# A change to a kernel

A Trainium2 kernel in raw Bass. Each change is traced through the code before it is run; then its result is given, and at the end why.

## The inputs

From the reference program:

~~~python
D_MODEL = 1024
BATCH = 1
SEQ = 256
DEPTH = 2
HEAD_DIM = 64
NSA_HEADS = 6
NSA_KV_GROUPS = 2
NSA_REP = NSA_HEADS // NSA_KV_GROUPS
N_BRANCH = 3
CMP_LEN = 32
CMP_STRIDE = 16
CMP_HIDDEN = 2 * HEAD_DIM
SEL_BLOCK = 64
SEL_TOP_N = 16
WINDOW = 512
NSA_Q_BLOCK = 32
MLA_HEADS = 5
MLA_Q_RANK = 256
MLA_KV_RANK = 128
MLA_NOPE_DIM = 64
MLA_ROPE_DIM = 32
MLA_V_DIM = 64
ATTN_Q_BLOCK = 128
RET_HEADS = 5
RET_CHUNK = 128
ROPE_THETA = 500000.0
PARTIAL_ROPE_DIM = HEAD_DIM // 4
RET_THETA = 10000.0
D_FF = 4 * D_MODEL
NORM_EPS = 1e-6
NEG_INF = -1e30
FORCE_SCORE = 1e9
NSA_Q_W = NSA_HEADS * HEAD_DIM
NSA_KV_W = NSA_KV_GROUPS * HEAD_DIM
NSA_GATE_W = NSA_HEADS * N_BRANCH
MLA_OUT_W = MLA_HEADS * MLA_V_DIM
RET_W = RET_HEADS * HEAD_DIM
MIX_WIDTH = NSA_Q_W + MLA_OUT_W + RET_W
IN_SIZES = (NSA_Q_W, NSA_KV_W, NSA_KV_W, NSA_KV_W, NSA_KV_W, NSA_KV_W, NSA_KV_W, NSA_GATE_W,
            MLA_Q_RANK, MLA_KV_RANK, MLA_ROPE_DIM, RET_W, RET_W, RET_W, RET_W)
CONV_K = 3
def setup_inputs(seed=0):
    out = dict(first_inputs(seed))
    for name, value in second_inputs(seed + 1).items():
        if name != "x":
            out[name + "_2"] = value
    return out
def setup_inputs(seed=0):
    import zlib
    import numpy as np
    out = dict(_drawn_inputs(seed))
    spreads = {}
    factors = {'cmp_pos_k': 8.0,
     'mla_q_norm': 8.0,
     'mla_kv_norm': 8.0,
     'ret_gn_gain': 6.011,
     'pool_scale_2': 3.314,
     'q_norm_w_2': 8.0,
     'k_norm_w_2': 8.0}
    for name, (base, spread) in spreads.items():
        noise = np.random.default_rng([zlib.crc32(name.encode()), seed]).standard_normal(out[name].shape)
        drawn = base * np.exp(spread * noise) if base else spread * noise
        out[name] = __import__('jax').numpy.asarray(drawn.astype(out[name].dtype))
    for name, factor in factors.items():
        out[name] = (out[name] * factor).astype(out[name].dtype)
    return out
~~~

## The kernel

This version passes the check below. Parts that the changes do not touch are left out, as marked.

~~~python
import concourse.bass as bass
from concourse import mybir
from contextlib import ExitStack
import numpy as np
F32 = mybir.dt.float32
I32 = mybir.dt.int32
F32R = mybir.dt.float32r
ALU = mybir.AluOpType
ACT = mybir.ActivationFunctionType
AX = mybir.AxisListType
P = 128
D = 1024
S = 256
TT = S // P
KC = D // P
LAYERS = 2
HD = 64
NSA_HEADS, REP, N_BRANCH = 6, 3, 3
CMP_LEN, CMP_STRIDE = 32, 16
N_CMP = (S - CMP_LEN) // CMP_STRIDE + 1
NP16 = 16
MLA_HEADS, MLA_Q, MLA_PE = 5, 96, 32
RET_HEADS = 5
D_FF1 = 4096
F1 = D_FF1 // P
ATTN_HEADS = 8
# ... lines 27 to 31 left out
GELU_C = 0.7978845608028654
# ... lines 33 to 42 left out
VS, VW, GT, RV, RG = 0, 128, 256, 274, 594
# ... lines 44 to 67 left out
    kind, j = tiles[t]
    n = 2 * j + half if isinstance(j, int) else None
    if kind in ("tm", "v"):
        return f"{kind}{j}{TT - 1}"
    if kind in ("cmpk", "cmpv"):
# ... lines 73 to 75 left out
    if kind in ("wout", "up", "gate", "mix"):
# ... lines 77 to 89 left out
HEADS1 = [("slc", h) for h in range(NSA_HEADS)] + [("win", h) for h in range(NSA_HEADS)] \
    + [("mla", h) for h in range(MLA_HEADS)]
NH1, NH2 = len(HEADS1), ATTN_HEADS
def down_steps(kf):
    out = []
    for n in range(KC):
        for k in range(kf):
            if (n * kf + k) % 8 == 7 and k < kf - 1:
# ... lines 98 to 103 stand in the diff
        out.append(u)
        if i >= 1 and UNITS1[i - 1] in ROPED1:
            out.append("rot_" + UNITS1[i - 1])
    out += ["ssq", "ssk"]
    for j in range(4):
        for t in range(TT):
# ... lines 110 to 135 stand in the diff
def order2():
    out = ["ss1"]
    for b in range(len(UNITS2) + 3):
        if b < 8:
            out.append(UNITS2[b])
        if 1 <= b < 9:
# ... lines 142 to 155 left out
class Turns:
    def __init__(self, names, full, drained):
        self.names, self.base, self.free_base = names, full, drained
        self.at = {n: i for i, n in enumerate(names)}
# ... lines 160 to 163 left out
    def bank(self, name):
        return self.turn[name] % BANKS
    def full(self, name, layer):
        return layer * self.total + (self.base + self.at[name] + 1)
# ... lines 168 to 170 left out
    def drained(self, name, layer):
        return self.free(name, layer) + 1
    def after(self, layers):
        return self.base + layers * self.total, [f + layers * u for f, u in zip(self.free_base, self.uses)]
A1 = Turns(order1(), 0, [1] * BANKS)
AF = Turns(["ssf"], *A1.after(LAYERS))
A2 = Turns(order2(), *AF.after(1))
CONSTS = {}
def _place(table, items):
    at = 0
# ... lines 181 to 192 left out
UQ, UKV, W2K, W2V = 0, 960, 1600, 1728
def constants():
    c = np.zeros((P, N_CONST), np.float32)
    def put(name, a):
        at, w = CONSTS[name]
# ... lines 198 to 235 left out
    win = np.array([[2, 8], [4, 16]])
# ... lines 237 to 239 left out
def trn_kernel(nc, consts, vec1, vec2, once, pos, xin, stream, out):
    ctx = ExitStack()
    with ctx:
        def sb(name, shape, dt=F32):
            return ctx.enter_context(nc.sbuf_tensor(name, shape, dt))
        def bank(name):
            return ctx.enter_context(nc.psum_tensor(name, [P, 512], F32))
# ... lines 247 to 262 left out
        BIG = 24 * S
        WORK = F1 * S * 2 - BIG
        region_at = nc.sbuf_base
        region = sb("region", [P, F1 * S * 2])
# ... lines 267 to 269 left out
        big = region[:, 0:BIG].rearrange("p (c s) -> p c s", s=S)
# ... lines 271 to 294 left out
        rope1 = piece(11, S)
        tokm = piece(TT, TM1)
        qm = piece(MLA_HEADS, S)
        km = piece(MLA_HEADS, S)
        vm = piece(TT, 320)
        hid = piece(2, 32)
        gel = piece(3, 64)
        kcT = piece(NP16)
        grep = piece(2, 96)
        vbd = piece(384)
        pc = piece(192)
        pcT = piece(S)
        cst12 = piece(3, 12)
        gate = piece(TT, 18)
# ... lines 309 to 341 left out
        decayed = [flat(sq_h[:, 0:4, :])[:, 640:1024], flat(big[:, 6:8, :])[:, 0:384]]
        gn_squares = flat(sq_h[:, 0:3, :])[:, 0:640]
        ada_p = [big[:, 8 + 4 * j:12 + 4 * j, :].rearrange("p c s -> p (c s)") for j in range(2)]
        sq2 = big[:, 8:16, :]
        raw = big[:, 0:16, :]
        mixed = big[:, 16:24, :].rearrange("p a s -> p (a s)").rearrange("p (t f) -> p t f", t=TT)
# ... lines 348 to 354 stand in the diff
        ps_o = bank("ps_o")
        def C(name, rows=P):
            at, w = CONSTS[name]
            return cst[0:rows, at:at + w]
        def V1(name, i=None):
            at, w = VEC1[name]
            return v1[:, at:at + w] if i is None else v1[:, at + i:at + i + 1]
        def V2(name, i=None):
            at, w = VEC2[name]
# ... lines 364 to 368 left out
        acc_full = sem("acc_full")
        acc_drained = [sem(f"acc_drained{i}") for i in range(BANKS)]
# ... lines 371 to 390 left out
        rope_ready = sem("rope_ready")
        lat_ready = sem("lat_ready")
# ... lines 393 to 395 left out
        ge = sem("ge")
        hid_ready = sem("hid_ready")
        gel_ready = sem("gel_ready")
        grep_ready = sem("grep_ready")
        km_ready = sem("km_ready")
        kcT_ready = sem("kcT_ready")
        vbd_ready = sem("vbd_ready")
        csub = sem("csub")
        cexp = sem("cexp")
        pc_ready = sem("pc_ready")
        gexp = sem("gexp")
        gate_ready = sem("gate_ready")
        rw_ready = sem("rw_ready")
# ... lines 409 to 416 left out
        o_full, o_drained = sem("o_full"), sem("o_drained")
# ... lines 418 to 436 left out
        def ret_q(hh):
            return (slice(64 * (hh % 2), 64 * (hh % 2) + 64), 5 + hh // 2) if hh < 4 else (slice(0, 64), 9)
        def ret_k(hh):
            return (slice(64 * (hh % 2), 64 * (hh % 2) + 64), 7 + hh // 2) if hh < 4 else (slice(0, 64), 10)
        def head1(i):
# ... lines 442 to 444 left out
            rows, r = q_nsa(hh)
# ... lines 446 to 467 left out
        def ro_(hh):
            return ro_all(0).rearrange("p (t f) -> p t f", t=TT)[:, :, 64 * hh:64 * hh + 64]
        def rgx_():
            return ro_all(1).rearrange("p (t f) -> p t f", t=TT)
# ... lines 472 to 510 left out
        def _(pe):
# ... lines 512 to 518 left out
            def open_acc(name):
                tn = state["turns"]
                assert tn.turn[name] == state["next"], name
                state["next"] += 1
                pe.wait_ge(acc_drained[tn.bank(name)], tn.free(name, state["layer"]))
                return acc[tn.bank(name)]
            def tile(kind, j):
                t = state["tiles"].index((kind, j))
                slot = t % RING
                n = len([u for u in range(len(state["tiles"])) if u % RING == slot])
                pe.wait_ge(got[slot], state["layer"] * (16 * n) + 16 * (state["visits"][slot] + t // RING + 1))
                return ring[:, slot, :]
# ... lines 531 to 583 left out
            def rotate(name, m, src, rows=slice(0, P)):
                a = open_acc("rot_" + name)
                pe.matmul(a[rows, 0:S], m, src, start=True, stop=True).then_inc(acc_full, 1)
            def drained(name):
                tn = state["turns"]
                pe.wait_ge(acc_drained[tn.bank(name)], tn.drained(name, state["layer"]))
            def attention(head, n, base, filler):
                L = state["layer"]
                for i in range(n + 2):
# ... lines 593 to 605 left out
                    if i >= 2:
# ... lines 607 to 609 left out
                        pe.wait_ge(o_drained, L * n + (base + j + 1))
# ... lines 611 to 615 left out
            pe.sem_inc(s_drained, 2)
            pe.sem_inc(pt_copied, 1)
            pe.sem_inc(o_drained, 1)
            hs = lambda c: (hH[:, c, :], hL[:, c, :])
            with pe.Fori(0, LAYERS) as L:
                enter(A1, L, TILES1, [0] * RING, SU1, 0)
                sum_squares("ss1", L * 8)
                def rot1(u):
                    drained(u)
# ... lines 625 to 634 left out
                a = open_acc("ssq")
                pe.matmul(a[:, 0:S], C("ones"), latsq3[:, 0, :], start=True, stop=False)
                pe.matmul(a[:, 0:S], C("ones"), latsq3[:, 1, :], start=False, stop=True).then_inc(acc_full, 1)
                pe.wait_ge(latsq, L * 3 + 3)
                a = open_acc("ssk")
# ... lines 640 to 646 stand in the diff
                    for m in range(16):
# ... lines 648 to 689 stand in the diff
                            rows = slice(64 * g, 64 * g + 64)
                            at = 48 * t + 16 * r
# ... lines 692 to 728 stand in the diff
                    for t in range(TT):
                        last = pe.transpose(a[:, t * P:(t + 1) * P], mixed[:, t, c * P:(c + 1) * P], C("ident"))
                    last.then_inc(acc_full, 1)
                for c in range(KC):
                    drained(f"mt{c}")
# ... lines 734 to 741 left out
            with pe.Fori(0, LAYERS) as L:
                enter(A2, L, TILES2, VISITS2, SU2, LO2)
                sum_squares("ss1", L * 8 + Q2)
                for b in range(len(UNITS2) + 3):
                    if b < 8:
                        project(UNITS2[b], hs, H2 if b == 0 else None)
                    if 1 <= b < 9:
                        pe.wait_ge(raw2_sq, L * 8 + b)
                        a = open_acc("ss_" + UNITS2[b - 1])
                        pe.matmul(a[:, 0:S], C("half"), sq2[:, b - 1, :], start=True, stop=True).then_inc(acc_full, 1)
# ... lines 752 to 799 left out
        def _(act):
# ... lines 801 to 812 left out
            def link(ins):
                own[0] += 1
                ins.then_inc(act_step, 1)
                act.wait_ge(act_step, own[0])
# ... lines 817 to 819 left out
            def full(tn, name, L):
                act.wait_ge(acc_full, tn.full(name, L))
                return psum_of(tn, name)
            def take(tn, name, L, dst, rows=slice(0, P), n=S, func=ACT.Copy, **kw):
                a = full(tn, name, L)
                act.activation(dst, a[rows, 0:n], func, **kw).then_inc(acc_drained[tn.bank(name)], 1)
# ... lines 826 to 867 left out
            def attention(n, base, L, extra):
                for i in range(n + 1):
                    if i < n:
                        act.wait_ge(nmax_ready, L * n + (base + i + 1))
                        act.activation(pr[:, i % 2, 0:P], sm[:, i % 2, 0:P], ACT.Exp,
                                       bias=nmax[:, i, 0:1], accum_out=psumv[:, i, 0:1])
                        act.activation(pr[:, i % 2, P:3 * P], sm[:, i % 2, P:3 * P], ACT.Exp,
                                       bias=nmax[:, i, 1:2], accum_out=psumv[:, i, 1:2]).then_inc(p_ready, 1)
                    if i >= 1:
                        act.wait_ge(pt_full, L * n + (base + i))
                        act.activation(prT[:, (i - 1) % 2, :], ps_t[:, 0:3 * P], ACT.Copy).then_inc(pt_copied, 1)
                    extra(i)
            with act.Fori(0, LAYERS) as L:
# ... lines 881 to 886 left out
                for i, u in enumerate(UNITS1):
                    take(A1, u, L, raw[:, i, :])
                    if u in ("cq0", "cq1", "ckv"):
                        k = ("cq0", "cq1", "ckv").index(u)
                        act.wait_ge(acc_drained[A1.bank(u)], A1.drained(u, L))
                        act.activation(latsq3[:, k, :], raw[:, i, :], ACT.Square).then_inc(latsq, 1)
                    feed(i + 1 + SPLIT)
                estimate(A1, "ssq", L, 0)
                estimate(A1, "ssk", L, 1)
                for j in range(4):
                    for t in range(TT):
                        take(A1, f"tm{j}{t}", L, tokm[:, t, 256 * j:256 * j + TM_W[j]], n=TM_W[j])
# ... lines 899 to 933 stand in the diff
                    ada(i)
                attention(NH1, 0, L, behind)
                ada(NH1 + 1)
                feed(24 + SPLIT)
                ada(NH1 + 2)
                for c in range(KC):
                    a = full(A1, f"mt{c}", L)
                    act.activation(hH[:, c, :], a[:, 0:S], ACT.Copy).then_inc(tH_ready, 1)
                out_and_norm(24, L * (2 * KC), A1, L)
                round_h(L * (2 * KC) + KC)
                for n in range(F1):
# ... lines 945 to 948 left out
                    act.wait_ge(acc_drained[A1.bank(f"up{n}")], A1.drained(f"up{n}", L))
# ... lines 950 to 1017 left out
        def _(dve):
            own = [0]
            def link(ins):
                own[0] += 1
                ins.then_inc(dve_step, 1)
                dve.wait_ge(dve_step, own[0])
# ... lines 1024 to 1027 left out
            TTN, TSC, STT = nc.vector.tensor_tensor, nc.vector.tensor_scalar, nc.vector.scalar_tensor_tensor
# ... lines 1029 to 1054 left out
            def full(tn, name, L):
                dve.wait_ge(acc_full, tn.full(name, L))
                return psum_of(tn, name)
# ... lines 1058 to 1098 left out
            def rope(tn, name, L, src, tab, outs, signal, rows=slice(0, P)):
                turn_of_rope[0] ^= 1
                tc, ts = tcs[:, turn_of_rope[0], :], tss[:, turn_of_rope[0], :]
                TTN(tc[rows, :], src, trig[rows, 0, tab, :], ALU.mult)
                a = full(tn, "rot_" + name, L)
                TTN(ts[rows, :], a[rows, 0:S], trig[rows, 1, tab, :], ALU.mult)\
                    .then_inc(acc_drained[tn.bank("rot_" + name)], 1)
                dve.wait_ge(acc_drained[tn.bank("rot_" + name)], tn.drained("rot_" + name, L))
                for dst, part in outs:
                    last = TTN(dst, tc[part, :], ts[part, :], ALU.add)
                last.then_inc(signal, 1)
# ... lines 1110 to 1118 left out
            with dve.Fori(0, LAYERS) as L:
# ... lines 1120 to 1161 left out
                for i, u in enumerate(UNITS1):
                    if i >= 1 and UNITS1[i - 1] in ROPED1:
                        rope1_block(UNITS1[i - 1])
                    if u == "vc":
                        dve.wait_ge(acc_drained[A1.bank(u)], A1.drained(u, L))
# ... lines 1167 to 1172 left out
                for c in range(2):
                    STT(cqn[:, c, :], raw[:, 7 + c, :], V1("qn", c), rstd[:], ALU.mult, ALU.mult).then_inc(lat_ready, 1)
                dve.wait_ge(y_ready, L * Y1 + 3)
                refine(1, None)
                STT(cqn[:, 2, :], raw[:, 9, :], V1("kvn", 0), rstd[:], ALU.mult, ALU.mult).then_inc(lat_ready, 1)
                rope1_block("r4")
# ... lines 1179 to 1243 stand in the diff
                    link(nc.vector.reciprocal(coef[:, i, :], psumv[:, i, :]))
                    if kind != "mla":
                        b = 3 * hh + (1 if kind == "slc" else 2)
                        link(TTN(coef[:, i, :].unsqueeze(2), coef[:, i, :].unsqueeze(2), gate[:, :, b:b + 1], ALU.mult))
# ... lines 1248 to 1255 stand in the diff
                            last = STT(m, o, coef[:, i, t:t + 1], m, ALU.mult, ALU.add)
                    last.then_inc(o_drained, 1)
                def ada(j):
                    t = TILES1.index(("ada", j))
                    n = len([u for u in range(T1) if u % RING == t % RING])
                    dve.wait_ge(got[t % RING], L * (16 * n) + 16 * (t // RING + 1))
                    if j >= 1:
                        dve.wait_ge(ada_dve, L * N_ADA + j)
                    STT(ada_v, ring[:, t % RING, 0:UNIT], 1.0, cb2, ALU.mult, ALU.mult, accum_out=adac[:, 2 * j:2 * j + 1])\
                        .then_inc(ada_dve, 1)
                def decay_scores(hh):
                    a = full(A1, f"rs{hh}", L)
                    w = decayed[hh % 2]
                    if hh >= 2:
                        dve.wait_ge(acc_full, A1.full(f"ro{hh - 2}", L))
                    TTN(w[:, 0:S], a[:, 0:S], decay[:, hh, :], ALU.mult)
                    TTN(w[:, S:S + P], a[:, S:S + P], decay[:, hh, 0:P], ALU.mult).then_inc(rw_ready, 1)
                    dve.wait_ge(rw_ready, L * RET_HEADS + (hh + 1))
                    dve.sem_inc(acc_drained[A1.bank(f"rs{hh}")], 1)
                o10 = ro_all(0).rearrange("p (h d) -> p h d", d=HD)
# ... lines 1276 to 1303 stand in the diff
                    if i < NH1:
# ... lines 1305 to 1313 stand in the diff
                dve.sem_inc(mixed_ready, 1)
                feed(24 + SPLIT)
                for c in range(KC):
                    dve.wait_ge(tH_ready, L * KC + (c + 1))
                    rest_of(hL[:, c, :], psum_of(A1, f"mt{c}")[:, 0:S], hH[:, c, :])\
                        .then_inc(acc_drained[A1.bank(f"mt{c}")], 1)
                for n in range(KC):
                    a = full(A1, f"wo{n}", L)
                    TTN(x[:, n, :], a[:, 0:S], x[:, n, :], ALU.add).then_inc(x_ready, 1)
                    dve.wait_ge(x_ready, L * (2 * KC) + (n + 1))
                    dve.sem_inc(acc_drained[A1.bank(f"wo{n}")], 1)
                    feed(24 + n + 1 + SPLIT)
                dve.wait_ge(ada_act, L * N_ADA + N_ADA)
                dve.wait_ge(ada_dve, L * N_ADA + N_ADA)
# ... lines 1328 to 1332 left out
                for n in range(F1):
                    dve.wait_ge(acc_drained[A1.bank(f"up{n}")], A1.drained(f"up{n}", L))
# ... lines 1335 to 1338 left out
                def evac(n):
                    a = full(A1, f"dn{n}", L)
                    TTN(x[:, n, :], a[:, 0:S], x[:, n, :], ALU.add).then_inc(x_ready, 1)
# ... lines 1342 to 1482 left out
            def link(ins):
                own[0] += 1
                ins.then_inc(pool_step, 1)
                pool.wait_ge(pool_step, own[0])
# ... lines 1487 to 1529 left out
        cols.update(kc=np.r_[384:512], vc=np.r_[512:640], ks=np.r_[640:768], kw=np.r_[896:1024],
                    cq0=np.r_[1170:1298], cq1=np.r_[1298:1426], ckv=np.r_[1426:1554], kpe=np.r_[1490:1586],
                    rqa=np.r_[1586:1714], rqb=np.r_[1714:1842], rka=np.r_[1906:2034], rkb=np.r_[2034:2162],
                    r4=np.r_[1842:1906, 2162:2226])
        tm = np.r_[768:896, 1024:1152, 1152:1170, 2226:2546, 2546:2866]
        w1k, w1v = i["cmp_w1_k"][l], i["cmp_w1_v"][l]
        for t, (kind, j) in enumerate(TILES1):
# ... lines 1537 to 1566 left out
        for t, (kind, j) in enumerate(TILES2):
# ... lines 1568 to 1632 left out
~~~

## The check

Each version is built for the chip and then run in the instruction-level simulator with its race detector on. The run must end, and the outputs must be finite and agree with the reference within bounds. A version can fail by a data race, a semaphore race, a deadlock, NaN or inf, wrong values, a read of memory that it has not written, or a refusal by the build. The simulator fills memory that was never written with NaN and refuses most reads of bytes that still belong to an earlier tile. The race detector takes semaphore waits and drains, with what follows from them, as order. Queue order serves between TensorE's matmuls and transposes, except in the row-tile case below; on another engine it does not order a compute instruction's write after an earlier compute instruction's read, whatever the distance. It also counts as data races, when nothing orders them, two engines on one PSUM bank and 32-partition quadrant, reads included; two matmuls from different row tiles of one tiling mode into one bank and quadrant; and two Pool instructions in which different Q7 cores both read or both write the same 16 partitions, the cores being counted from each operand's start partition. A wait on an engine's compute instruction covers its earlier compute instructions. Most reads of SBUF or PSUM bytes last written under another tensor's name are refused, padding included.

## Change 1, to the kernel above

~~~diff
--- before.py
+++ after.py
@@ -98,6 +98,29 @@
                 out.append(f"dn{n}.{k}")
         out.append(f"dn{n}")
     return out
+N_ADA = 24
+def ada_at(i):
+    first, steps = 6, NH1 + 2 - 6
+    if i < first:
+        return range(i // 2, (i + 1) // 2)
+    return range(3 + (N_ADA - 3) * (i - first) // steps, 3 + (N_ADA - 3) * (i + 1 - first) // steps)
+def behind1(i):
+    steps = {
+        0: ["hidk"],
+        1: ["hidv", "mq0"],
+        2: ["mq1", "rot_mq0", "mk0", "mk1"],
+        3: ["mq2", "rot_mq1", "mk2", "mk3"],
+        4: ["mq3", "rot_mq2", "mk4", "mv0", "kcc"],
+        5: ["mq4", "rot_mq3", "mv1", "vbd"],
+        6: ["rot_mq4", "cs0", "cs1"],
+        7: ["rs0"],
+        8: ["rs1", "ro0"],
+        9: ["ct", "rs2", "ro1"],
+        10: ["co0", "co1", "rs3", "ro2"],
+        11: ["rs4", "ro3"],
+        12: ["ro4"],
+    }
+    return steps.get(i, [])
 def order1():
     out = ["ss1"]
     for i, u in enumerate(UNITS1):
@@ -110,26 +133,11 @@
             out.append(f"tm{j}{t}")
             if (j, t) == (0, 0):
                 out.append("rot_r4")
-    out += ["hidk", "hidv"]
-    for h in range(MLA_HEADS):
-        out.append(f"mq{h}")
-        if h >= 1:
-            out.append(f"rot_mq{h - 1}")
-    out.append(f"rot_mq{MLA_HEADS - 1}")
-    out += [f"mk{h}" for h in range(MLA_HEADS)] + [f"mv{t}" for t in range(TT)]
-    out += ["kcc", "vbd", "cs0", "cs1", "ct", "co0", "co1"]
-    for h in range(RET_HEADS + 1):
-        if h < RET_HEADS:
-            out.append(f"rs{h}")
-        if h >= 1:
-            out.append(f"ro{h - 1}")
+    for i in range(NH1 + 2):
+        out += behind1(i)
     out += [f"mt{c}" for c in range(KC)] + [f"wo{n}" for n in range(KC)] + ["ss2"]
     out += [f"up{n}" for n in range(F1)]
     return out + down_steps(F1)
-N_ADA = 24
-def ada_at(i):
-    steps = NH1 + 2
-    return range(N_ADA * i // steps, N_ADA * (i + 1) // steps)
 def gates_at(i):
     steps = NH2 + 2
     return range(GATES * i // steps, GATES * (i + 1) // steps)
@@ -348,7 +356,7 @@
         fk = [big[:, 16 + 2 * j:18 + 2 * j, :].rearrange("p a s -> p (a s)")[:, 0:480]
               .rearrange("p (m g n) -> p m g n", m=16, g=2) for j in range(2)]
         xk = [big[:, 20 + 2 * j:22 + 2 * j, :] for j in range(2)]
-        cqn = big[:, 12:15, :]
+        cqn = big[:, 3:6, :]
         acc = [bank(f"acc{i}") for i in range(BANKS)]
         ps_s = [bank(f"ps_s{i}") for i in range(2)]
         ps_t = bank("ps_t")
@@ -640,7 +648,12 @@
                 pe.matmul(a[:, 0:S], C("ones"), latsq3[:, 2, :], start=True, stop=True).then_inc(acc_full, 1)
                 for j in range(4):
                     project_tokens("tm", j, TM_W[j])
-                for j, kind in enumerate(("k", "v")):
+                drained("tm30")
+                drained("tm31")
+                pe.wait_ge(rope_ready, L * 17 + 12)
+                uq_of = lambda tl: tl[:, UQ:UQ + 960].rearrange("p (c n) -> p c n", c=2)
+                def hidden(kind):
+                    j = ("k", "v").index(kind)
                     tl = tile("cmp" + kind, 0).rearrange("p (m n) -> p m n", m=16)
                     pe.wait_ge(f_ready, L * 2 + (j + 1))
                     a = open_acc("hid" + kind)
@@ -648,42 +661,44 @@
                         last = pe.matmul(a[:, 0:30], tl[:, m, :], fk[j][:, m, :, :].rearrange("p g n -> p (g n)"),
                                          start=m == 0, stop=m == 15)
                     last.then_inc(acc_full, 1)
-                tl = tile("small", 0)
-                uq = tl[:, UQ:UQ + 960].rearrange("p (c n) -> p c n", c=2)
-                pe.wait_ge(lat_ready, L * 3 + 2)
-                for hh in range(MLA_HEADS + 1):
-                    if hh < MLA_HEADS:
-                        a = open_acc(f"mq{hh}")
-                        for c in range(2):
-                            last = pe.matmul(a[0:96, 0:S], uq[:, c, 96 * hh:96 * hh + 96], cqn[:, c, :],
-                                             start=c == 0, stop=c == 1)
-                        last.then_inc(acc_full, 1)
-                    if hh >= 1:
-                        drained(f"mq{hh - 1}")
-                        rotate(f"mq{hh - 1}", C("rotm")[0:96, 0:96], qm[0:96, hh - 1, :], slice(0, 96))
-                pe.wait_ge(lat_ready, L * 3 + 3)
-                ukv = tl[:, UKV:UKV + 640]
-                for hh in range(MLA_HEADS):
+                def mla_queries(hh):
+                    if hh == 0:
+                        pe.wait_ge(lat_ready, L * 3 + 3)
+                    uq = uq_of(tile("small", 0))
+                    a = open_acc(f"mq{hh}")
+                    for c in range(2):
+                        last = pe.matmul(a[0:96, 0:S], uq[:, c, 96 * hh:96 * hh + 96], cqn[:, c, :],
+                                         start=c == 0, stop=c == 1)
+                    last.then_inc(acc_full, 1)
+                def mla_rotate(hh):
+                    drained(f"mq{hh}")
+                    rotate(f"mq{hh}", C("rotm")[0:96, 0:96], qm[0:96, hh, :], slice(0, 96))
+                def mla_keys(hh):
                     a = open_acc(f"mk{hh}")
-                    pe.matmul(a[0:64, 0:S], ukv[:, 128 * hh:128 * hh + 64], cqn[:, 2, :], start=True, stop=True)\
+                    at = UKV + 128 * hh
+                    pe.matmul(a[0:64, 0:S], tile("small", 0)[:, at:at + 64], cqn[:, 2, :], start=True, stop=True)\
                         .then_inc(acc_full, 1)
-                for t in range(TT):
+                def mla_values(t):
                     a = open_acc(f"mv{t}")
                     pe.matmul(a[:, 0:320], cqn[:, 2, t * P:(t + 1) * P],
-                              ukv.rearrange("p (h n) -> p h n", h=MLA_HEADS)[:, :, 64:128], start=True, stop=True)\
+                              tile("small", 0)[:, UKV:UKV + 640].rearrange("p (h n) -> p h n", h=MLA_HEADS)[:, :, 64:128],
+                              start=True, stop=True).then_inc(acc_full, 1)
+                def compressed_keys():
+                    pe.wait_ge(gel_ready, L + 1)
+                    a = open_acc("kcc")
+                    pe.matmul(a[:, 0:32], tile("small", 0)[:, W2K:W2K + 128], hid[:, 0, :], start=True, stop=True)\
                         .then_inc(acc_full, 1)
-                pe.wait_ge(gel_ready, L + 1)
-                a = open_acc("kcc")
-                pe.matmul(a[:, 0:32], tl[:, W2K:W2K + 128], hid[:, 0, :], start=True, stop=True).then_inc(acc_full, 1)
-                pe.wait_ge(grep_ready, L + 1)
-                a = open_acc("vbd")
-                for g in range(2):
-                    last = pe.matmul(a[0:96, 192 * g:192 * g + 192], grep[:, g, :], tl[:, W2V:W2V + 192],
-                                     start=True, stop=True)
-                last.then_inc(acc_full, 1)
-                pe.wait_ge(kcT_ready, L * 2 + 2)
-                pe.wait_ge(rope_ready, L * 17 + 3)
-                for g in range(2):
+                def compressed_values():
+                    pe.wait_ge(grep_ready, L + 1)
+                    tl = tile("small", 0)
+                    a = open_acc("vbd")
+                    for g in range(2):
+                        last = pe.matmul(a[0:96, 192 * g:192 * g + 192], grep[:, g, :], tl[:, W2V:W2V + 192],
+                                         start=True, stop=True)
+                    last.then_inc(acc_full, 1)
+                def compressed_scores(g):
+                    if g == 0:
+                        pe.wait_ge(kcT_ready, L * 2 + 2)
                     a = open_acc(f"cs{g}")
                     for t in range(TT):
                         for r in range(REP):
@@ -692,37 +707,54 @@
                             last = pe.matmul(a[:, at:at + 16], rope1[rows, r, t * P:(t + 1) * P], kcT[rows, :],
                                              start=True, stop=True)
                     last.then_inc(acc_full, 1)
-                pe.wait_ge(pc_ready, L + 1)
-                a = open_acc("ct")
-                for t in range(TT):
-                    last = pe.transpose(a[0:96, t * P:(t + 1) * P], pc[:, 96 * t:96 * t + 96], C("ident"))
-                last.then_inc(acc_full, 1)
-                drained("ct")
-                pe.wait_ge(vbd_ready, L + 1)
-                for t in range(TT):
+                def compressed_transposes():
+                    pe.wait_ge(pc_ready, L + 1)
+                    a = open_acc("ct")
+                    for t in range(TT):
+                        last = pe.transpose(a[0:96, t * P:(t + 1) * P], pc[:, 96 * t:96 * t + 96], C("ident"))
+                    last.then_inc(acc_full, 1)
+                def compressed_outputs(t):
+                    if t == 0:
+                        drained("ct")
+                        pe.wait_ge(vbd_ready, L + 1)
                     a = open_acc(f"co{t}")
                     pe.matmul(a[:, 0:384], pcT[0:96, t * P:(t + 1) * P], vbd[0:96, :], start=True, stop=True)\
                         .then_inc(acc_full, 1)
-                pe.wait_ge(km_ready, L + 1)
-                pe.wait_ge(rope_ready, L * 17 + 17)
-                def retention(hh):
-                    if hh < RET_HEADS:
-                        a = open_acc(f"rs{hh}")
-                        rq, iq = ret_q(hh)
-                        rk, ik = ret_k(hh)
-                        pe.matmul(a[:, 0:S], rope1[rk, ik, 0:P], rope1[rq, iq, :], start=True, stop=True)
-                        pe.matmul(a[:, S:S + P], rope1[rk, ik, P:S], rope1[rq, iq, P:S], start=True, stop=True)\
-                            .then_inc(acc_full, 1)
-                    if 1 <= hh <= RET_HEADS:
-                        j = hh - 1
-                        pe.wait_ge(rw_ready, L * RET_HEADS + (j + 1))
-                        a = open_acc(f"ro{j}")
-                        w = decayed[j % 2]
-                        v = [tokm[:, t, RV + 64 * j:RV + 64 * j + 64] for t in range(TT)]
-                        pe.matmul(a[:, 0:HD], w[:, 0:P], v[0], start=True, stop=True)
-                        pe.matmul(a[:, HD:2 * HD], w[:, P:S], v[0], start=True, stop=False)
-                        pe.matmul(a[:, HD:2 * HD], w[:, S:S + P], v[1], start=False, stop=True).then_inc(acc_full, 1)
-                attention(head1, NH1, 0, retention)
+                def retention_scores(hh):
+                    a = open_acc(f"rs{hh}")
+                    rq, iq = ret_q(hh)
+                    rk, ik = ret_k(hh)
+                    pe.matmul(a[:, 0:S], rope1[rk, ik, 0:P], rope1[rq, iq, :], start=True, stop=True)
+                    pe.matmul(a[:, S:S + P], rope1[rk, ik, P:S], rope1[rq, iq, P:S], start=True, stop=True)\
+                        .then_inc(acc_full, 1)
+                def retention_outputs(j):
+                    pe.wait_ge(rw_ready, L * RET_HEADS + (j + 1))
+                    a = open_acc(f"ro{j}")
+                    w = decayed[j % 2]
+                    v = [tokm[:, t, RV + 64 * j:RV + 64 * j + 64] for t in range(TT)]
+                    pe.matmul(a[:, 0:HD], w[:, 0:P], v[0], start=True, stop=True)
+                    pe.matmul(a[:, HD:2 * HD], w[:, P:S], v[0], start=True, stop=False)
+                    pe.matmul(a[:, HD:2 * HD], w[:, S:S + P], v[1], start=False, stop=True).then_inc(acc_full, 1)
+                def others(i):
+                    for name in behind1(i):
+                        n = int(name[-1]) if name[-1].isdigit() else None
+                        if name[:3] == "hid":
+                            hidden(name[3])
+                        elif name[:3] == "rot":
+                            mla_rotate(n)
+                        elif name == "kcc":
+                            compressed_keys()
+                        elif name == "vbd":
+                            compressed_values()
+                        elif name == "ct":
+                            compressed_transposes()
+                        else:
+                            {"mq": mla_queries, "mk": mla_keys, "mv": mla_values, "cs": compressed_scores,
+                             "co": compressed_outputs, "rs": retention_scores, "ro": retention_outputs}[name[:2]](n)
+                    if i == 2 * NSA_HEADS - 1:
+                        pe.wait_ge(km_ready, L + 1)
+                        pe.wait_ge(rope_ready, L * 17 + 17)
+                attention(head1, NH1, 0, others)
                 pe.wait_ge(mixed_ready, L + 1)
                 for c in range(KC):
                     a = open_acc(f"mt{c}")
@@ -899,35 +931,37 @@
                     feed(min(16 + 2 * (j + 1) + SPLIT, 24))
                 act.wait_ge(acc_drained[A1.bank("tm11")], A1.drained("tm11", L))
                 act.activation(gate, tokm[:, :, GT:GT + 18], ACT.Exp, scale=-1.0).then_inc(gexp, 1)
-                for j, kind in enumerate(("k", "v")):
-                    a = full(A1, "hid" + kind, L)
-                    act.activation(gel[:, 0, 30 * j:30 * j + 30], a[:, 0:30], ACT.Copy)\
-                        .then_inc(acc_drained[A1.bank("hid" + kind)], 1)
-                for hh in range(MLA_HEADS):
-                    take(A1, f"mq{hh}", L, qm[0:96, hh, :], rows=slice(0, 96))
-                for hh in range(MLA_HEADS):
-                    take(A1, f"mk{hh}", L, km[0:64, hh, :], rows=slice(0, 64))
-                for t in range(TT):
-                    take(A1, f"mv{t}", L, vm[:, t, :], n=320)
-                act.wait_ge(ge, L * 2 + 1)
-                act.activation(gel[:, 1, 0:60], gel[:, 1, 0:60], ACT.Exp, scale=-2.0 * GELU_C).then_inc(ge, 1)
-                act.wait_ge(csub, L + 1)
-                act.activation(pc[:], pc[:], ACT.Exp).then_inc(cexp, 1)
-                take(A1, "ct", L, pcT[0:96, :], rows=slice(0, 96))
-                for t in range(TT):
-                    take(A1, f"co{t}", L, mixed[:, t, 0:384], n=384)
-                act.activation(rgx_(), tokm[:, :, RG:RG + 320], ACT.Tanh, scale=0.5).then_inc(gexp, 1)
                 def ada(i):
                     for j in ada_at(i - 1) if i >= 1 else ():
                         act.wait_ge(ada_pool, L * N_ADA + (j + 1))
                         act.activation(ada_p[j % 2], ada_p[j % 2], ACT.Copy, accum_out=adac[:, 2 * j + 1:2 * j + 2])\
                             .then_inc(ada_act, 1)
                 def behind(i):
-                    if 2 <= i < RET_HEADS + 2:
-                        a = full(A1, f"ro{i - 2}", L)
-                        act.activation(ro_(i - 2), a[:, 0:2 * HD].rearrange("p (t d) -> p t d", t=TT), ACT.Copy)\
-                            .then_inc(acc_drained[A1.bank(f"ro{i - 2}")], 1)
-                    if i == 11:
+                    if i == 3:
+                        act.wait_ge(ge, L * 2 + 1)
+                        act.activation(gel[:, 1, 0:60], gel[:, 1, 0:60], ACT.Exp, scale=-2.0 * GELU_C).then_inc(ge, 1)
+                    if i == 7:
+                        act.wait_ge(csub, L + 1)
+                        act.activation(pc[:], pc[:], ACT.Exp).then_inc(cexp, 1)
+                    if i == 8:
+                        act.activation(rgx_(), tokm[:, :, RG:RG + 320], ACT.Tanh, scale=0.5).then_inc(gexp, 1)
+                    for name in behind1(i) + [n for n in behind1(i - 1) if n[:2] == "ro" and n[:3] != "rot"]:
+                        n = int(name[-1]) if name[-1].isdigit() else None
+                        if name[:3] == "hid":
+                            take(A1, name, L, gel[:, 0, 30 * (name == "hidv"):30 * (name == "hidv") + 30], n=30)
+                        elif name[:2] == "mq":
+                            take(A1, name, L, qm[0:96, n, :], rows=slice(0, 96))
+                        elif name[:2] == "mk":
+                            take(A1, name, L, km[0:64, n, :], rows=slice(0, 64))
+                        elif name[:2] == "mv":
+                            take(A1, name, L, vm[:, n, :], n=320)
+                        elif name == "ct":
+                            take(A1, name, L, pcT[0:96, :], rows=slice(0, 96))
+                        elif name[:2] == "ro" and name[:3] != "rot" and name in behind1(i - 1):
+                            a = full(A1, name, L)
+                            act.activation(ro_(n), a[:, 0:2 * HD].rearrange("p (t d) -> p t d", t=TT), ACT.Copy)\
+                                .then_inc(acc_drained[A1.bank(name)], 1)
+                    if i == 17:
                         act.wait_ge(gn_v, L + 1)
                         link(act.activation(gnst[:, 3, :], gnst[:, 2, :], ACT.Ln))
                         act.activation(gnst[:, 3, :], gnst[:, 3, :], ACT.Exp, scale=-0.5).then_inc(gn_y, 1)
@@ -1179,65 +1213,10 @@
                 shifted(vraw, 1)
                 for j in range(4):
                     feed(min(16 + 2 * (j + 1) + SPLIT, 24))
-                for kind in ("k", "v"):
-                    dve.wait_ge(acc_drained[A1.bank("hid" + kind)], A1.drained("hid" + kind, L))
-                gx, gu, gd = gel[:, 0, 0:60], gel[:, 1, 0:60], gel[:, 2, 0:60]
-                link(TTN(gu, gx, gx, ALU.mult))
-                link(TSC(gu, gu, 0.044715, 1.0, ALU.mult, ALU.add))
-                TTN(gu, gu, gx, ALU.mult).then_inc(ge, 1)
-                for hh in range(MLA_HEADS):
-                    dve.wait_ge(acc_drained[A1.bank(f"mq{hh}")], A1.drained(f"mq{hh}", L))
-                    rope(A1, f"mq{hh}", L, qm[64:96, hh, :], 1, [(qm[64:96, hh, :], slice(64, 96))], rope_ready, slice(64, 96))
-                dve.wait_ge(ge, L * 2 + 2)
-                link(TSC(gd, gu, 1.0, None, ALU.add))
-                link(nc.vector.reciprocal(gu, gd))
-                link(nc.vector.memset(hid[:, :, :], 0.0))
-                TTN(hid[:, 0, :].rearrange("p (g n) -> p g n", g=2)[:, :, 0:N_CMP],
-                    gel[:, 0, 0:30].rearrange("p (g n) -> p g n", g=2), gel[:, 1, 0:30].rearrange("p (g n) -> p g n", g=2),
-                    ALU.mult)
-                TTN(hid[:, 1, :].rearrange("p (g n) -> p g n", g=2)[:, :, 0:N_CMP],
-                    gel[:, 0, 30:60].rearrange("p (g n) -> p g n", g=2), gel[:, 1, 30:60].rearrange("p (g n) -> p g n", g=2),
-                    ALU.mult).then_inc(gel_ready, 1)
-                dve.wait_ge(gel_ready, L + 1)
-                for g in range(2):
-                    last = nc.vector.tensor_copy(grep[:, g, :].rearrange("p (h n) -> p h n", h=NSA_HEADS),
-                                                 hid[:, 1, 16 * g:16 * g + 16].unsqueeze(1).to_broadcast([P, NSA_HEADS, 16]))
-                last.then_inc(grep_ready, 1)
-                a = full(A1, "kcc", L)
-                nc.vector.tensor_copy(kcT[0:64, :], a[0:64, 0:16]).then_inc(kcT_ready, 1)
-                nc.vector.tensor_copy(kcT[64:128, :], a[64:128, 16:32]).then_inc(kcT_ready, 1)
-                dve.wait_ge(kcT_ready, L * 2 + 2)
-                dve.sem_inc(acc_drained[A1.bank("kcc")], 1)
-                a = full(A1, "vbd", L)
-                TTN(vbd[0:96, :].rearrange("p (h d) -> p h d", h=NSA_HEADS), a[0:96, 0:384].rearrange("p (h d) -> p h d", h=NSA_HEADS),
-                    C("bmask", 96).unsqueeze(2).to_broadcast([96, NSA_HEADS, HD]), ALU.mult).then_inc(vbd_ready, 1)
-                dve.wait_ge(vbd_ready, L + 1)
-                dve.sem_inc(acc_drained[A1.bank("vbd")], 1)
                 dve.wait_ge(gexp, L * 2 + 1)
                 link(TSC(gate, gate, 1.0, None, ALU.add))
                 nc.vector.reciprocal(gate, gate).then_inc(gate_ready, 1)
                 dve.wait_ge(gate_ready, L + 1)
-                split = lambda v: v.rearrange("p (t g n) -> p g t n", t=TT, g=2)
-                for g in range(2):
-                    a = full(A1, f"cs{g}", L)
-                    STT(split(pc)[:, g, :, :], a[:, 0:96].rearrange("p (t n) -> p t n", t=TT), HD ** -0.5,
-                        split(C("cmask"))[:, g, :, :], ALU.mult, ALU.add).then_inc(acc_drained[A1.bank(f"cs{g}")], 1)
-                    dve.wait_ge(acc_drained[A1.bank(f"cs{g}")], A1.drained(f"cs{g}", L))
-                pc3 = pc.rearrange("p (h n) -> p h n", n=NP16)
-                bc = lambda v: v.unsqueeze(2).to_broadcast([P, 12, NP16])
-                link(nc.vector.tensor_reduce(cst12[:, 0, :], pc3, AX.X, ALU.max))
-                TTN(pc3, pc3, bc(cst12[:, 0, :]), ALU.subtract).then_inc(csub, 1)
-                dve.wait_ge(cexp, L + 1)
-                link(TTN(pc[:], pc[:], C("ckeep"), ALU.mult))
-                link(nc.vector.tensor_reduce(cst12[:, 1, :], pc3, AX.X, ALU.add))
-                link(TSC(cst12[:, 1, :], cst12[:, 1, :], 1e-30, None, ALU.max))
-                link(nc.vector.reciprocal(cst12[:, 2, :], cst12[:, 1, :]))
-                g4 = gate.rearrange("p t (h b) -> p t h b", b=N_BRANCH)
-                link(TTN(cst12[:, 2, :].rearrange("p (t h) -> p t h", t=TT), cst12[:, 2, :].rearrange("p (t h) -> p t h", t=TT),
-                         g4[:, :, :, 0], ALU.mult))
-                TTN(pc3, pc3, bc(cst12[:, 2, :]), ALU.mult).then_inc(pc_ready, 1)
-                for t in range(TT):
-                    dve.wait_ge(acc_drained[A1.bank(f"co{t}")], A1.drained(f"co{t}", L))
                 def output(i):
                     kind, hh = HEADS1[i]
                     dve.wait_ge(p_ready, L * NH1 + (i + 1))
@@ -1248,8 +1227,9 @@
                     dve.wait_ge(o_full, L * NH1 + (i + 1))
                     for t in range(TT):
                         o = ps_o[:, 64 * t:64 * t + 64]
-                        if kind == "mla":
-                            m = mixed[:, t, 384 + 64 * hh:448 + 64 * hh]
+                        if kind != "win":
+                            m = mixed[:, t, 384 + 64 * hh:448 + 64 * hh] if kind == "mla" else \
+                                mixed[:, t, 64 * hh:64 * hh + 64]
                             last = TSC(m, o, coef[:, i, t:t + 1], None, ALU.mult)
                         else:
                             m = mixed[:, t, 64 * hh:64 * hh + 64]
@@ -1276,28 +1256,115 @@
                 s10 = gn_squares.rearrange("p (h d) -> p h d", d=HD)
                 gx_ = rgx_()
                 bg = lambda v: v.unsqueeze(2).to_broadcast([P, 10, HD])
+                def gelu_argument():
+                    for kind in ("k", "v"):
+                        dve.wait_ge(acc_drained[A1.bank("hid" + kind)], A1.drained("hid" + kind, L))
+                    gx, gu = gel[:, 0, 0:60], gel[:, 1, 0:60]
+                    link(TTN(gu, gx, gx, ALU.mult))
+                    link(TSC(gu, gu, 0.044715, 1.0, ALU.mult, ALU.add))
+                    TTN(gu, gu, gx, ALU.mult).then_inc(ge, 1)
+                def gelu():
+                    gu, gd = gel[:, 1, 0:60], gel[:, 2, 0:60]
+                    dve.wait_ge(ge, L * 2 + 2)
+                    link(TSC(gd, gu, 1.0, None, ALU.add))
+                    link(nc.vector.reciprocal(gu, gd))
+                    link(nc.vector.memset(hid[:, :, :], 0.0))
+                    for j in range(2):
+                        last = TTN(hid[:, j, :].rearrange("p (g n) -> p g n", g=2)[:, :, 0:N_CMP],
+                                   gel[:, 0, 30 * j:30 * j + 30].rearrange("p (g n) -> p g n", g=2),
+                                   gel[:, 1, 30 * j:30 * j + 30].rearrange("p (g n) -> p g n", g=2), ALU.mult)
+                    last.then_inc(gel_ready, 1)
+                    dve.wait_ge(gel_ready, L + 1)
+                    for g in range(2):
+                        last = nc.vector.tensor_copy(grep[:, g, :].rearrange("p (h n) -> p h n", h=NSA_HEADS),
+                                                     hid[:, 1, 16 * g:16 * g + 16].unsqueeze(1).to_broadcast([P, NSA_HEADS, 16]))
+                    last.then_inc(grep_ready, 1)
+                def rotate_query(hh):
+                    dve.wait_ge(acc_drained[A1.bank(f"mq{hh}")], A1.drained(f"mq{hh}", L))
+                    rope(A1, f"mq{hh}", L, qm[64:96, hh, :], 1, [(qm[64:96, hh, :], slice(64, 96))], rope_ready,
+                         slice(64, 96))
+                def take_keys():
+                    a = full(A1, "kcc", L)
+                    nc.vector.tensor_copy(kcT[0:64, :], a[0:64, 0:16]).then_inc(kcT_ready, 1)
+                    nc.vector.tensor_copy(kcT[64:128, :], a[64:128, 16:32]).then_inc(kcT_ready, 1)
+                    dve.wait_ge(kcT_ready, L * 2 + 2)
+                    dve.sem_inc(acc_drained[A1.bank("kcc")], 1)
+                def mask_values():
+                    a = full(A1, "vbd", L)
+                    TTN(vbd[0:96, :].rearrange("p (h d) -> p h d", h=NSA_HEADS),
+                        a[0:96, 0:384].rearrange("p (h d) -> p h d", h=NSA_HEADS),
+                        C("bmask", 96).unsqueeze(2).to_broadcast([96, NSA_HEADS, HD]), ALU.mult).then_inc(vbd_ready, 1)
+                    dve.wait_ge(vbd_ready, L + 1)
+                    dve.sem_inc(acc_drained[A1.bank("vbd")], 1)
+                pc3 = pc.rearrange("p (h n) -> p h n", n=NP16)
+                bc = lambda v: v.unsqueeze(2).to_broadcast([P, 12, NP16])
+                def compressed_softmax():
+                    split = lambda v: v.rearrange("p (t g n) -> p g t n", t=TT, g=2)
+                    for g in range(2):
+                        a = full(A1, f"cs{g}", L)
+                        STT(split(pc)[:, g, :, :], a[:, 0:96].rearrange("p (t n) -> p t n", t=TT), HD ** -0.5,
+                            split(C("cmask"))[:, g, :, :], ALU.mult, ALU.add).then_inc(acc_drained[A1.bank(f"cs{g}")], 1)
+                        dve.wait_ge(acc_drained[A1.bank(f"cs{g}")], A1.drained(f"cs{g}", L))
+                    link(nc.vector.tensor_reduce(cst12[:, 0, :], pc3, AX.X, ALU.max))
+                    TTN(pc3, pc3, bc(cst12[:, 0, :]), ALU.subtract).then_inc(csub, 1)
+                def compressed_weights():
+                    dve.wait_ge(cexp, L + 1)
+                    link(TTN(pc[:], pc[:], C("ckeep"), ALU.mult))
+                    link(nc.vector.tensor_reduce(cst12[:, 1, :], pc3, AX.X, ALU.add))
+                    link(TSC(cst12[:, 1, :], cst12[:, 1, :], 1e-30, None, ALU.max))
+                    link(nc.vector.reciprocal(cst12[:, 2, :], cst12[:, 1, :]))
+                    g4 = gate.rearrange("p t (h b) -> p t h b", b=N_BRANCH)
+                    link(TTN(cst12[:, 2, :].rearrange("p (t h) -> p t h", t=TT),
+                             cst12[:, 2, :].rearrange("p (t h) -> p t h", t=TT), g4[:, :, :, 0], ALU.mult))
+                    TTN(pc3, pc3, bc(cst12[:, 2, :]), ALU.mult).then_inc(pc_ready, 1)
+                def add_compressed():
+                    dve.wait_ge(o_drained, L * NH1 + 11)
+                    for t in range(TT):
+                        a = full(A1, f"co{t}", L)
+                        TTN(mixed[:, t, 0:384], a[:, 0:384], mixed[:, t, 0:384], ALU.add)\
+                            .then_inc(acc_drained[A1.bank(f"co{t}")], 1)
+                        dve.wait_ge(acc_drained[A1.bank(f"co{t}")], A1.drained(f"co{t}", L))
+                def others(i):
+                    if i == 2:
+                        gelu_argument()
+                    if 3 <= i < 3 + MLA_HEADS:
+                        rotate_query(i - 3)
+                    if i == 3:
+                        gelu()
+                    if i == 5:
+                        take_keys()
+                    if i == 6:
+                        mask_values()
+                    if i == 7:
+                        compressed_softmax()
+                    if i == 8:
+                        compressed_weights()
+                    if i == 11:
+                        add_compressed()
+                    if 7 <= i < 7 + RET_HEADS:
+                        decay_scores(i - 7)
+                    group_norm(i)
                 def group_norm(i):
-                    if i == 7:
-                        for hh in range(RET_HEADS):
-                            dve.wait_ge(acc_drained[A1.bank(f"ro{hh}")], A1.drained(f"ro{hh}", L))
+                    if i == 14:
+                        dve.wait_ge(acc_drained[A1.bank(f"ro{RET_HEADS - 1}")], A1.drained(f"ro{RET_HEADS - 1}", L))
                         link(nc.vector.tensor_reduce(gnst[:, 0, :], o10, AX.X, ALU.add))
                         link(TSC(gnst[:, 1, :], gnst[:, 0, :], 1.0 / HD, None, ALU.mult))
-                    elif i == 8:
+                    if i == 15:
                         link(TTN(o10, o10, bg(gnst[:, 1, :]), ALU.subtract))
                         link(TTN(s10, o10, o10, ALU.mult))
-                    elif i == 9:
+                    if i == 16:
                         link(nc.vector.tensor_reduce(gnst[:, 4, :], s10, AX.X, ALU.add))
                         TSC(gnst[:, 2, :], gnst[:, 4, :], 1.0 / HD, EPS, ALU.mult, ALU.add).then_inc(gn_v, 1)
-                    elif i == 10:
+                    if i == 12:
                         dve.wait_ge(gexp, L * 2 + 2)
                         link(STT(gx_, gx_, 1.0, tokm[:, :, RG:RG + 320], ALU.add, ALU.mult))
-                    elif i == 11:
+                    if i == 13:
                         link(TTN(gx_, gx_, V1("gn").unsqueeze(1).to_broadcast([P, TT, 320]), ALU.mult))
-                    elif i == 13:
+                    if i == 18:
                         dve.wait_ge(gn_y, L + 1)
                         refine(0, None, gnst[:, 2, :], gnst[:, 3, :], gnst[:, 4, :], gnst[:, 5, :])
                         link(TTN(o10, o10, bg(gnst[:, 5, :]), ALU.mult))
-                    elif i == 14:
+                    if i == 18:
                         link(STT(mixed[:, :, 704:1024], ro_all(0).rearrange("p (t f) -> p t f", t=TT), 0.5, gx_,
                                  ALU.mult, ALU.mult))
                 for i in range(NH1 + 2):
@@ -1305,9 +1372,7 @@
                         scores(i, NH1, 0, L, scale1(i))
                     if i >= 2:
                         output(i - 2)
-                    if i < RET_HEADS:
-                        decay_scores(i)
-                    group_norm(i)
+                    others(i)
                     for j in ada_at(i):
                         ada(j)
                 dve.wait_ge(o_drained, L * NH1 + (NH1 + 1))
~~~

### Trace

1. Hunks in order.
 - `ada_at` is respaced, `behind1` is added, and `order1` takes hidk..ro4 from `behind1`.
 - `cqn` moves from `big[12:15]` to `big[3:6]`.
 - PE: the compressed and MLA matmuls become fillers of `attention`, as the retention ones already were, with new waits on `tm30`, `tm31` and `rope_ready` 12.
 - ACT: the takes move into `behind(i)`, with GELU exp at 3, pc exp at 7, tanh at 8 and the norm at 17.
 - DVE: a block is removed before `output`; slc heads now set `mixed`; `others(i)` and the shifted `group_norm` are added.

2. Turn order. There are eight PSUM banks, less `ps_s` x2, `ps_t` and `ps_o`, so BANKS is 4. Numbering from hidk: hidk0 hidv1 mq0=2 mq1=3 rot0=4 mk0=5 mk1=6 mq2=7 rot1=8 mk2=9 mk3=10 mq3=11 rot2=12 mk4=13 mv0=14 kcc=15 mq4=16 rot3=17 mv1=18 vbd=19 rot4=20 cs0=21 cs1=22 rs0=23 rs1=24 ro0=25 ct=26 rs2=27 ro1=28 co0=29 co1=30 rs3=31 ro2=32 rs4=33 ro3=34 ro4=35. The PE filler walks the same list, so `assert tn.turn[name] == state["next"]` holds. Turn k opens once k-4 is drained.

3. Does ACT drain everything assigned to it? `behind(i)` takes hid, mq, mk, mv and ct of step i, and ro of step i-1. For a ro of step i itself, `name in behind1(i - 1)` is false; `rot_` is excluded. ro4 (step 12) is taken at 13, and ACT's loop reaches 17. rot, kcc, vbd, cs, rs and co are DVE's. Each turn has one drainer.

4. Deadlock, early trips. PE3: mq2 needs mq1 (ACT2); rot1 needs rot0, drained at DVE3. DVE3 first runs `output(1)`, which needs PE3's output matmul. Is the filler after that matmul? The call stands in left-out lines (593-605 or 611-615). Placed last, there is no cycle. Placed earlier, PE3 would block. The printed lines do not decide this.

5. Same trips, filler taken as last. DVE2 `gelu_argument` needs hidk and hidv (ACT0, ACT1) and gives ge=1; ACT3 exp gives ge=2; DVE3 `gelu` then gives gel_ready and grep_ready. DVE3 runs `rotate_query(0)` before `gelu`, and rot0 was issued at PE2. ACT3 needs nmax 4 from DVE3's `scores`, which comes earlier. This chain ends.

6. Middle trips. PE4: kcc needs mq3 drained (ACT4, whose `pt_full` 4 comes from PE4's earlier transposes) and gel_ready. PE5: mq4 needs rot2 (DVE5), vbd needs kcc (DVE5 `take_keys`). PE6: cs0 needs rot3 (DVE6), cs1 needs mv1 (ACT5). PE7: rs0 needs vbd (DVE6). DVE7 runs rotate 4, softmax, then decay 0; ACT7 waits for csub, which precedes the decay. PE8: rs1 needs rot4, ro0 needs cs0 and rw_ready 1, all DVE7.

7. Late trips. PE9: ct needs pc_ready (DVE8, after cexp from ACT7). ACT9 takes ct before ro0, and ct does not need ro0's bank. PE10: co0 needs ro0 (ACT9), co1 needs ct (ACT9), rs3 needs rs2 (DVE9), ro2 needs ro1 (ACT10). PE11: rs4 needs co0, drained by DVE11 `add_compressed`, which runs before `decay_scores(4)`. ro3 needs co1 and rw 4. PE12: ro4 needs rs3 (DVE10) and rw 5 (DVE11). DVE14 waits for ro4 (ACT13). gn_v at DVE16, ACT17, DVE18 also run forward.

8. `mixed` sums. Heads 0..5 are slc, 6..11 win, 12..16 mla. Slc writes with `TSC`, win adds six outputs later with `link` waits between. `o_drained` starts at 1, so after `output(9)` it is 11; DVE11's `wait_ge(..., L * NH1 + 11)` covers that output. After each add, `dve.wait_ge(acc_drained...)` precedes `output(10)` and `output(11)`. All three branches land once.

9. `mixed` overlays `fk` (big 16..19) and `xk` (20..23). First write: DVE2 `output(0)`, after `o_full` 1. The PE matmul behind it follows hidv, the last `fk` reader, in program order, and the Trainium skill's TensorE page says matmuls complete in program order. `f_ready` 2 precedes hidv, so producers of `fk` are also done. No race.

10. Removed waits. `lat_ready` 2 then 3 becomes 3 at mq0, stronger. `rope_ready` 3 becomes 12 before any head; 17 less five MLA rotations is 12. The final 17 and km_ready are waited at i=11, before head 12's scores. `qm` rows are complete at DVE7. `km` 0:64 is covered by mk4's drain (turn 17 waits on turn 13) and `vm` by mv1's (turn 22). Token values for early heads are covered by `drained("tm31")`.

11. `cqn` at big[3:6]. Why it moved: `ada_p` spans big 8..15 and ada 0 now runs at step 1, while `cqn` is read until mv1 at PE5. The new place avoids `ada_p` and `decayed[1]` (big 6..7). Later writers such as tanh at ACT8 come after ACT5's wait on mv1, so even an overlay of `ro_all` there would be ordered. Is raw[3:6] dead when `STT(cqn...)` writes? `shifted(vraw, 1)` comes afterwards; the definition of `vraw` and UNITS1's order are left out, so this stays open.

12. Ring. ada steps: i=1,3,5 give 0,1,2; i=6 gives 3; i=18 ends at 23. Holding back ada 3 until vbd frees `small` fits. `small` is read last by vbd, after mv1 in step 5. The release rule is partly left out. ACT's calls 18 and 19 still reach `ada_at(18)`.

13. Pool's guard on `ada_p` is left out. A guard on something now late in attention would stall ACT2 at `ada_pool` 1. Nothing printed shows it.

14. Operands: `split(pc)`, `TTN` from one PSUM source plus `mixed`, and the ACT 96-row takes are forms already used and legal. `gexp` second increment is at ACT8; DVE12 waits for it, and the first wait precedes the loop. cs0 and cs1 use different row tiles but different banks.

15. Weighing: no fault follows from the printed lines. The riskiest new access is `cqn` in big[3:6], closed on the later side by ACT's mv1 take before the tanh, and open only on the unseen `vraw`. The bank chain closes at every trip, given the filler last. A pass is forecast, with deadlock or wrong values as the remaining risks.

Verdict before the run: it passes the check (chance of passing: 66 in 100).

### Result

The version passed the check.

## Why change 1 passed

A near version failed with a data race:

~~~text
RaceCondition: Single-core race (core 0)
READ(region) without proper synchronization with prior op WRITE(region) which is DVE instruction #259, but this READ is only synchronized with DVE instructions through #258.
Prior Instruction I-11791 : DVE TensorScalarPtr wait:S[o_full]>=R[DVE_tmp_11592] out=[dt.float32@region_set+4288:[[16384, 128], [1, 64]]] in=[dt.float32@ps_o_set:[[512, 128], [1, 64]], dt.float32@coef_set+18:[[34, 128], [1, 1]], dt.float32@region_set+4288:[[16384, 128], [1, 64]]] op0=AluOpType.mult reverse0=False op1=AluOpType.add reverse1=False apply_transpose=False is_tensor_scalar_addr=False is_scalar_tensor_tensor=True is_tensor_tensor_scan=False negate_second_output=False 
[cut]
~~~

From that version to this one:

~~~diff
--- before.py
+++ after.py
@@ -1319,4 +1319,5 @@
                     TTN(pc3, pc3, bc(cst12[:, 2, :]), ALU.mult).then_inc(pc_ready, 1)
                 def add_compressed():
+                    dve.wait_ge(o_drained, L * NH1 + 11)
                     for t in range(TT):
                         a = full(A1, f"co{t}", L)
@@ -1346,6 +1347,5 @@
                 def group_norm(i):
                     if i == 14:
-                        for hh in range(RET_HEADS):
-                            dve.wait_ge(acc_drained[A1.bank(f"ro{hh}")], A1.drained(f"ro{hh}", L))
+                        dve.wait_ge(acc_drained[A1.bank(f"ro{RET_HEADS - 1}")], A1.drained(f"ro{RET_HEADS - 1}", L))
                         link(nc.vector.tensor_reduce(gnst[:, 0, :], o10, AX.X, ALU.add))
                         link(TSC(gnst[:, 1, :], gnst[:, 0, :], 1.0 / HD, None, ALU.mult))
~~~

The weak point is `add_compressed`. Compressed attention used to reach `mixed` before the heads. Now slc heads store there, win heads add to it, and at step 11 `TTN(mixed[:, t, 0:384], a[:, 0:384], mixed[:, t, 0:384], ALU.add)` reads it straight after `output(9)`. `dve.wait_ge(o_drained, L * NH1 + 11)` orders that read: one initial increment plus ten outputs make 11.

The near version lacks this line. Its message names the write: `coef_set+18` is `coef[:, 9, 0]`, head win 3 at t=0, and `region_set+4288` is 4096 + 192, the start of `mixed[:, 0, 192:256]`. That is `output(9)`'s `STT`. The cut message does not show the reader; likely it is the co0 `TTN`, covered only through #258.

The deciding rule comes from the check and the message: queue order on DVE does not order the read after the write. The Trainium skill's VectorE page agrees that a same-engine read-after-write needs a semaphore, though it adds that one intervening DVE op removed the stale read in its measurement. At t=0 the t=1 `STT` stands between, so harm on a chip is unclear (not run).

The other differing lines cut five ro waits to ro4's. ACT drains ro0 to ro4 in order, so the last covers all. No message concerns them.

The trace in hindsight. The forecast was right. Step 8 decided it: it quoted the `o_drained` wait and counted 11 correctly. Recounted: turns 0 to 35, the bank chain of steps 4 to 7, 17 less five as 12, ada 3 at i=6 and ada 23 at i=18. Step 15 ranked the `cqn` move as riskiest, while the near run broke at the `mixed` read that step 8 had closed. Steps 2 and 4 to 7 rest on unprinted BANKS and filler placement, step 11 on `vraw`, step 12 on ring release and step 13 on Pool's guard. The pass settles in the simulator that none of these deadlocks or gives wrong values. Step 9 closed `xk` without its readers printed; the pass settles that too.

To carry over. When a change moves an accumulation so that one DVE op reads what the preceding DVE ops wrote, count the semaphore wait that covers the last writer, initial increments included, instead of relying on queue order.
